# A change to a kernel

A Trainium2 kernel in Tile. Each change is traced through the code before it is run; then its result is given, and at the end why.

## The inputs

From the reference program:

~~~python
D_MODEL = 1024
BATCH = 1
SEQ = 512
DEPTH = 1
POOL_WINDOWS = (2, 4, 8, 16)
POOL_GROUPS = len(POOL_WINDOWS)
POOL_WIDTH = D_MODEL
POOL_GROUP = POOL_WIDTH // POOL_GROUPS
SGU_CHUNK = 128
SGU_WIDTH = D_MODEL
SGU_HEADS = 8
SGU_HEAD_DIM = SGU_WIDTH // SGU_HEADS
N_BRANCHES = 2
IN_WIDTH = POOL_WIDTH + 2 * SGU_WIDTH + N_BRANCHES * D_MODEL
D_FF = 2816
CONV_WIDTH = 3
PLE_DIM = 256
EPS = 1e-6
kernel_name = "hybrid_pool_sgu_convffn_ple"
_drawn_inputs = setup_inputs
def setup_inputs(seed: int = 0) -> dict:
    key = jax.random.key(seed)
    ks = jax.random.split(key, 24)
    f32 = jnp.float32
    L, D = DEPTH, D_MODEL
    def nrm(k, shape, scale):
        return jax.random.normal(k, shape, f32) * scale
    def gain(k, shape):
        return 1.0 + 0.05 * jax.random.normal(k, shape, f32)
    return {
        "x": nrm(ks[0], (BATCH, SEQ, D), 1.0),
        "p": nrm(ks[1], (DEPTH, BATCH, SEQ, PLE_DIM), 1.0),
        "mix_norm": gain(ks[2], (L, D)),
        "w_in": nrm(ks[3], (L, D, IN_WIDTH), D ** -0.5),
        "w_pool": nrm(ks[4], (L, POOL_GROUPS, POOL_GROUP, POOL_GROUP), POOL_GROUP ** -0.5),
        "pool_scale": gain(ks[5], (L, POOL_WIDTH)),
        "sgu_norm": gain(ks[6], (L, SGU_WIDTH)),
        "w_spatial": nrm(ks[7], (L, SGU_HEADS, SGU_CHUNK, SGU_CHUNK), 0.5 * SGU_CHUNK ** -0.5),
        "b_spatial": gain(ks[8], (L, SGU_HEADS, SGU_CHUNK)),
        "w_branch_a": nrm(ks[9], (L, POOL_WIDTH, D), POOL_WIDTH ** -0.5),
        "w_branch_b": nrm(ks[10], (L, SGU_WIDTH, D), SGU_WIDTH ** -0.5),
        "w_out": nrm(ks[11], (L, D, D), D ** -0.5),
        "ffn_norm": gain(ks[12], (L, D)),
        "w_up": nrm(ks[13], (L, D, 2 * D_FF), D ** -0.5),
        "conv_w": nrm(ks[14], (L, CONV_WIDTH, 2 * D_FF), CONV_WIDTH ** -0.5),
        "conv_b": nrm(ks[15], (L, 2 * D_FF), 0.02),
        "w_down": nrm(ks[16], (L, D_FF, D), D_FF ** -0.5),
        "ple_norm": gain(ks[17], (L, D)),
        "w_ple_gate": nrm(ks[18], (L, D, D), D ** -0.5),
        "w_ple": nrm(ks[19], (L, PLE_DIM, D), PLE_DIM ** -0.5),
        "final_norm": gain(ks[20], (D,)),
    }
def setup_inputs(seed=0):
    import zlib
    import numpy as np
    out = dict(_drawn_inputs(seed))
    spreads = {}
    factors = {'sgu_norm': 22.593,
     'b_spatial': 3.796,
     'conv_b': 4.319,
     'ple_norm': 74.622,
     'pool_scale': 4.297,
     'ffn_norm': 3.277}
    for name, (base, spread) in spreads.items():
        noise = np.random.default_rng([zlib.crc32(name.encode()), seed]).standard_normal(out[name].shape)
        drawn = base * np.exp(spread * noise) if base else spread * noise
        out[name] = __import__('jax').numpy.asarray(drawn.astype(out[name].dtype))
    for name, factor in factors.items():
        out[name] = (out[name] * factor).astype(out[name].dtype)
    return out
~~~

## The kernel

This version passes the check below. Lines that stand in the diff are not repeated here, as marked.

~~~python
from contextlib import ExitStack
import concourse.bass as bass
import concourse.tile as tile
from concourse import mybir
from concourse.masks import make_identity
F32 = mybir.dt.float32
F32R = mybir.dt.float32r
AF = mybir.ActivationFunctionType
ALU = mybir.AluOpType
PSUM = bass.MemoryType.PSUM
P = 128
T = 512
H = T // 2
D = 1024
KD = D // P
NT = T // P
FF = 2816
KF = FF // P
HEADS = 8
WINDOWS = (2, 4, 8, 16)
PAD = 16
EPS = 1e-6
# ... lines 23 to 123 stand in the diff
        if scale is None:
            S.copy(b[:, 0, :], src)
            V.tensor_tensor(b[:, 1, :], src, b[:, 0, :].bitcast(F32), op=ALU.subtract)
        else:
# ... lines 128 to 133 stand in the diff
        return pr[:, c + i:c + i + 1]
    ones = const.tile([P, P], F32, name="ones")
    V.memset(ones, 1.0)
    ones_r = const.tile([P, P], F32R, name="ones_r")
    S.copy(ones_r, ones)
    wake = pst.tile([P, P], F32, tag="st", name="wake")
    for _ in range(WAKE):
        PE.matmul(wake, ones, ones, start=True, stop=True)
    ident = const.tile([P, P], F32, name="ident")
    make_identity(nc, ident)
    neghalf = const.tile([P, NT], F32, name="neghalf")
    V.memset(neghalf, -0.5)
    edge = const.tile([P, len(WINDOWS), PAD], F32, name="edge")
    for gi, w in enumerate(WINDOWS):
        for t in range(w - 1):
            G.memset(edge[:, gi, t:t + 1], float(w) / float(t + 1))
    def rstd_of(ss):
        ms = small.tile([P, NT], F32, tag="ms", name="ms")
        V.tensor_scalar(ms, ss, 1.0 / D, EPS, op0=ALU.mult, op1=ALU.add)
        r = small.tile([P, NT], F32, tag="rt", name="rt")
        G.tensor_tensor(r, ms, neghalf, op=ALU.pow)
        return r
    class Norm:
        def __init__(self):
            self.acc = None
        def add(self, x):
            if self.acc is None:
                self.acc = tmp.tile([P, T], F32, tag="acc", name="acc", bufs=2)
                S.activation(self.acc, x, AF.Square)
            else:
                sq = work("sq")
                S.activation(sq, x, AF.Square)
                V.tensor_tensor(self.acc, self.acc, sq, op=ALU.add)
        def token(self):
            ss = pst.tile([P, NT], F32, tag="st", name="ss")
            for b in range(NT):
                PE.matmul(ss[:, b:b + 1], self.acc[:, b * P:(b + 1) * P], ones[:, 0:1], start=True, stop=True)
# ... lines 171 to 327 stand in the diff
        S.activation(cc, z, AF.Identity, scale=col(C_CW, 3 * i + 2), bias=col(C_CB, i))
        V.scalar_tensor_tensor(cc[:, 1:], z[:, :T - 1], col(C_CW, 3 * i + 1), cc[:, 1:],
                               op0=ALU.mult, op1=ALU.add)
        V.scalar_tensor_tensor(cc[:, 2:], z[:, :T - 2], col(C_CW, 3 * i), cc[:, 2:],
                               op0=ALU.mult, op1=ALU.add)
        return cc
    h = []
    for i in range(KF):
        a = conv(2 * i)
        S.activation(a, a, AF.Gelu)
        b = conv(2 * i + 1)
        V.tensor_tensor(a, a, b, op=ALU.mult)
        h.append(split(a))
# ... lines 341 to 420 stand in the diff
    a = {k: np.asarray(v) for k, v in i.items()}
# ... lines 422 to 427 stand in the diff
    up = ft(a["w_up"][0])
    cw, cb = a["conv_w"][0], a["conv_b"][0]
    def pairs(z):
        return np.stack([z[:KF], z[KF:]], 1).reshape(z.shape)
    cwt = pairs(cw.T.reshape(2 * KF, P, 3)).transpose(1, 0, 2).reshape(P, -1)
    cbt = pairs(cb.reshape(2 * KF, P)).T
    par = np.concatenate([cols(a["mix_norm"][0]), cols(a["pool_scale"][0]), cols(a["sgu_norm"][0]),
                          cols(a["ffn_norm"][0]), cols(a["ple_norm"][0]), cwt, cbt], 1)
    o = {
        "xT": a["x"][0].T.reshape(KD, P, T),
        "pT": a["p"][0, 0].T.reshape(2, P, T),
# ... lines 439 to 457 stand in the diff
    return {k: np.ascontiguousarray(o[k]) for k in _ORDER}
def kernel(**inputs):
    import concourse.bacc as bacc
    from concourse.bass_utils import run_bass_kernel_spmd
    arrays = _layout(inputs)
    nc = bacc.Bacc("TRN2", target_bir_lowering=False, num_devices=1)
    args = [nc.dram_tensor(f"in_{n}", arrays[n].shape, F32, kind="ExternalInput").ap() for n in _ORDER]
    out = nc.dram_tensor("out", (NT, P, D), F32, kind="ExternalOutput").ap()
    with tile.TileContext(nc) as tc, ExitStack() as ctx:
        trunk(ctx, tc, *args, out)
    r = run_bass_kernel_spmd(nc, [{f"in_{n}": arrays[n] for n in _ORDER}], core_ids=[0])
    return r.results[0]["out"].reshape(1, T, D)
~~~

## The check

Each version is built for the chip and then run in the instruction-level simulator with its race detector on. The run must end, and the outputs must be finite and agree with the reference within bounds. A version can fail by a data race, a semaphore race, a deadlock, NaN or inf, wrong values, a read of memory that it has not written, or a refusal by the build. The simulator fills memory that was never written with NaN and refuses most reads of bytes that still belong to an earlier tile. Tile gives a tile its slot at its first write; tiles of one tag take their slots in the order in which the code first writes them, while other ready work may be reordered; a deadlock over slots is found when the kernel is built.

## Change 1, to the kernel above

~~~diff
--- before.py
+++ after.py
@@ -23,101 +23,126 @@
 CW = 1024
 AHEAD = 2
 WAKE = 9
+NBLK = 45
+WB = 4
+HK = KD // 2
+LOADS = 4
 C_MIX, C_POOL, C_SGU, C_FFN, C_PLE = (8 * i for i in range(5))
 C_CW = 40
 C_CB = C_CW + 3 * 2 * KF
 NPAR = C_CB + 2 * KF
-def trunk(ctx, tc, xT, pT, wsT, par, bsp, w_p0, w_p1, w_v, w_u, w_ga, w_gb, w_pl,
+def trunk(ctx, tc, xT, pT, wsT, par, bsp, w_u0, w_u1, w_v, w_ga, w_gb, w_p, w_pl,
           w_a, w_b, w_o, w_up, w_dn, w_g, w_ple, gfin, out):
     nc = tc.nc
     const = ctx.enter_context(tc.tile_pool(name="const", bufs=1))
-    wp = ctx.enter_context(tc.tile_pool(name="wp", bufs=3))
-    xp = ctx.enter_context(tc.tile_pool(name="xp", bufs=8))
-    xgp = ctx.enter_context(tc.tile_pool(name="xgp", bufs=8))
-    blk = ctx.enter_context(tc.tile_pool(name="blk", bufs=22))
+    wp = ctx.enter_context(tc.tile_pool(name="wp", bufs=WB))
+    blk = ctx.enter_context(tc.tile_pool(name="blk", bufs=NBLK))
     tmp = ctx.enter_context(tc.tile_pool(name="tmp", bufs=1))
     small = ctx.enter_context(tc.tile_pool(name="small", bufs=2))
-    ps = ctx.enter_context(tc.tile_pool(name="ps", bufs=7, space=PSUM))
     pst = ctx.enter_context(tc.tile_pool(name="pst", bufs=1, space=PSUM))
+    ps = ctx.enter_context(tc.tile_pool(name="ps", bufs=5, space=PSUM))
+    psb = ctx.enter_context(tc.tile_pool(name="psb", bufs=1, space=PSUM))
     V, S, G, PE = nc.vector, nc.scalar, nc.gpsimd, nc.tensor
-    def chunk(src, cols=CW, keep=False, first=False):
-        raw = wp.tile([P, CW], F32, tag="raw", name="raw", bufs=3)
-        pool, th, tl = (blk, "blk", "blk") if keep else (wp, "hi", "lo")
-        hi = pool.tile([P, CW], F32R, tag=th, name="whi")
-        lo = pool.tile([P, CW], F32R, tag=tl, name="wlo")
-        nc.sync.dma_start(raw[:, :cols], src)
+    def block(name, shape=(2, T), dtype=F32):
+        return blk.tile([P, *shape], dtype, tag="blk", name=name)
+    def parts(raw, cols=CW, first=False):
+        hi = wp.tile([P, CW], F32R, tag="hi", name="whi")
+        lo = wp.tile([P, CW], F32R, tag="lo", name="wlo")
         (V.tensor_copy if first else S.copy)(hi[:, :cols], raw[:, :cols])
         V.tensor_tensor(lo[:, :cols], raw[:, :cols], hi[:, :cols].bitcast(F32), op=ALU.subtract)
         return hi, lo
     todo = []
+    loaded = []
     ready = []
+    def load_raw(src):
+        raw = block("raw", (CW,))
+        n = src.shape[-1]
+        nc.sync.dma_start(raw[:, :n], src)
+        return raw
     def plan(src, cols=CW, **kw):
-        todo.append((src, cols, kw))
-    def take(ahead=AHEAD):
-        while todo and len(ready) <= ahead:
-            src, cols, kw = todo.pop(0)
-            ready.append(chunk(src, cols, **kw))
+        got = []
+        todo.append((lambda: got.append(load_raw(src)), lambda: parts(got[0], cols, **kw)))
+    def plan_seven(w):
+        raw = {}
+        def unit(need, dst, kk, add=None):
+            def load():
+                if need:
+                    raw[need, kk] = load_raw(w["abdc".index(need), kk])
+            def cut():
+                t = raw[dst, kk]
+                if add:
+                    V.tensor_tensor(t, t, raw[add, kk], op=ALU.add)
+                return parts(t)
+            todo.append((load, cut))
+        for need, dst, add in (("a", "a", None), ("b", "a", "b"), ("c", "a", "c"), (None, "b", "c"),
+                               ("d", "a", "d"), (None, "d", None), (None, "c", None)):
+            for kk in range(2):
+                unit(need, dst, kk, add)
+    def prepare(loads=LOADS):
+        while todo and len(loaded) < loads:
+            load, cut = todo.pop(0)
+            load()
+            loaded.append(cut)
+        ready.append(loaded.pop(0)())
+    def take(ahead=AHEAD, loads=LOADS):
+        while (todo or loaded) and len(ready) <= ahead:
+            prepare(loads)
         return ready.pop(0)
+    flat = "p k f -> p (k f)"
     for k in range(KD):
-        plan(w_p0[k], 4 * P, first=k > 0)
-    flat = "p k f -> p (k f)"
+        plan(w_u0[k], 4 * P, first=k > 0)
     for f in range(KD - 4):
-        plan(w_p1[f].rearrange(flat))
-    for fh in range(2):
-        for kp in range(KD // 2):
-            plan(w_v[fh, kp].rearrange(flat))
-    for g2 in range(2):
+        plan(w_u1[f].rearrange(flat))
+    plan_seven(w_v)
+    plan_seven(w_ga)
+    plan_seven(w_gb)
+    def plan_map(g2):
         plan(w_pl[g2].rearrange("p g k d -> p (g k d)"))
-    for f in range(KD):
-        plan(w_ga[f].rearrange(flat))
-        plan(w_a[f].rearrange(flat))
-    for f in range(KD):
-        plan(w_u[f].rearrange(flat))
-    for f in range(KD):
-        plan(w_gb[f].rearrange(flat))
-        plan(w_b[f].rearrange(flat))
+    for i in range(KD):
+        plan(w_p[i].rearrange(flat))
+        plan(w_b[i // 4, i % 4].rearrange(flat))
+        if i in (4, 7):
+            plan_map(i // 5)
+    for i in range(KD):
+        plan(w_a[i // 4, i % 4].rearrange(flat))
     for f in range(KD):
         plan(w_o[f].rearrange(flat))
     for i in range(2 * KF):
         plan(w_up[i].rearrange(flat))
     DK = [(k0, min(8, KF - k0)) for k0 in range(0, KF, 8)]
-    for f in range(KD):
+    ORDER = [f for k in range(HK) for f in (k, HK + k)]
+    def plan_down(f, k0, n):
+        plan(w_dn[f, :, k0:k0 + n, :].rearrange(flat), n * P)
+    for f in ORDER[:-2]:
         for k0, n in DK:
-            plan(w_dn[f, :, k0:k0 + n, :].rearrange(flat), n * P)
+            plan_down(f, k0, n)
+    for k0, n in DK:
+        for f in ORDER[-2:]:
+            plan_down(f, k0, n)
     for k in range(2):
         plan(w_ple[k])
-    for k in range(KD):
-        plan(w_g[k], keep=True)
-    def mm3(o, w, a, first, last):
+    plan_seven(w_g)
+    def mm3(o, w, a, first, last, **kw):
         (wh, wl), (ah, al) = w, a
-        PE.matmul(o, wh, ah, start=first, stop=False)
-        PE.matmul(o, wh, al, start=False, stop=False)
-        PE.matmul(o, wl, ah, start=False, stop=last)
+        PE.matmul(o, wh, ah, start=first, stop=False, **kw)
+        PE.matmul(o, wh, al, start=False, stop=False, **kw)
+        PE.matmul(o, wl, ah, start=False, stop=last, **kw)
     def wslice(c, j, n=P):
         return c[0][:, j * n:(j + 1) * n], c[1][:, j * n:(j + 1) * n]
     def act(b, sl=slice(None)):
         return b[:, 0, sl], b[:, 1, sl]
     def work(name):
         return tmp.tile([P, T], F32, tag="work", name=name, bufs=8)
-    def padded(name):
-        t = tmp.tile([P, PAD + T], F32, tag="pad", name=name, bufs=4)
-        G.memset(t[:, :PAD], 0.0)
-        return t
     def bank():
         return ps.tile([P, T], F32, tag="mm", name="mm")
-    def project(chunks, acts):
-        o = bank()
-        n = len(acts)
-        k = 0
-        for c, m in chunks:
-            for j in range(m):
-                mm3(o, wslice(c, j), act(acts[k]), k == 0, k == n - 1)
-                k += 1
+    def proj8(acts, o=None):
+        o = bank() if o is None else o
+        c = take()
+        for k in range(KD):
+            mm3(o, wslice(c, k), act(acts[k]), k == 0, k == KD - 1)
         return o
-    def proj8(acts):
-        return project([(take(), KD)], acts)
     def split(src, scale=None):
-        b = blk.tile([P, 2, T], F32R, tag="blk", name="blk")
+        b = block("blk", (2, T), F32R)
         split_into(b, src, scale)
         return b
     def split_into(b, src, scale=None):
@@ -128,6 +153,8 @@
             S.activation(b[:, 0, :], src, AF.Copy, scale=scale)
             V.scalar_tensor_tensor(b[:, 1, :], src, scale, b[:, 0, :].bitcast(F32),
                                    op0=ALU.mult, op1=ALU.subtract)
+    def later(t, src):
+        V.tensor_copy(t, src)
     pr = const.tile([P, NPAR], F32, name="pr")
     nc.scalar.dma_start(pr[:, :KD], par[:, :KD])
     def col(c, i):
@@ -171,157 +198,275 @@
             return rstd_of(ss)
         def row(self, r):
             rb = pst.tile([P, T], F32, tag="st", name="rb")
-            dh = tmp.tile([P, PAD + T], F32R, tag="pad", name="dh", bufs=4)
-            dl = tmp.tile([P, PAD + T], F32R, tag="pad", name="dl", bufs=4)
+            dh, dl = (tmp.tile([P, T], F32R, tag="work", name=n, bufs=8) for n in ("dh", "dl"))
             for b in range(NT):
                 c = slice(b * P, (b + 1) * P)
                 V.tensor_scalar_mul(dh[:, c], ident, r[:, b:b + 1])
                 V.scalar_tensor_tensor(dl[:, c], ident, r[:, b:b + 1], dh[:, c].bitcast(F32),
                                        op0=ALU.mult, op1=ALU.subtract)
-            PE.matmul(rb, ones_r, dh[:, :T], start=True, stop=False)
-            PE.matmul(rb, ones_r, dl[:, :T], start=False, stop=True)
-            return rb
-        def row_sb(self, r):
-            rb = self.row(r)
+            PE.matmul(rb, ones_r, dh, start=True, stop=False)
+            PE.matmul(rb, ones_r, dl, start=False, stop=True)
             R = tmp.tile([P, T], F32, tag="R", name="R")
             S.copy(R, rb)
             return R
+    seeded = [psb.tile([P, T], F32, tag=f"sd{n}", name="sd") for n in range(2)]
+    def combine(k, s1, s2, E):
+        d = work("d").rearrange("p (a t) -> p a t", a=2)
+        e = work("e").rearrange("p (a t) -> p a t", a=2)
+        E.tensor_tensor(d[:, 0], s1[:, H:], s2[:, H:], op=ALU.subtract)
+        E.tensor_tensor(d[:, 1], d[:, 0], s1[:, :H], op=ALU.subtract)
+        E.tensor_tensor(e[:, 0], s1[:, :H], s1[:, H:], op=ALU.subtract)
+        E.tensor_tensor(e[:, 1], s2[:, :H], d[:, 1], op=ALU.add)
+        o = []
+        for src in (d, e):
+            t = block("cmb", (2, 2, H), F32R)
+            S.copy(t[:, :, 0], src)
+            V.tensor_tensor(t[:, :, 1], src, t[:, :, 0].bitcast(F32), op=ALU.subtract)
+            o.append(t)
+        return o
+    class Operand:
+        def __init__(self, whole, cmb):
+            self.whole, self.cmb = whole, cmb
+        def get(self, c, k, j):
+            if c in ("A11", "A12", "A22"):
+                t, c0 = self.whole[k + (HK if c[2] == "2" else 0)], H if c[1] == "2" else 0
+            else:
+                i = ("D", "S2", "S3", "E").index(c)
+                t, c0 = self.cmb[k][i // 2][:, i % 2], 0
+            return act(t, slice(c0 + j * P, c0 + (j + 1) * P))
+    def seven(op, drain, fill=(), tail=False):
+        fill = list(fill)
+        def product(o, c, first=False):
+            for kk in range(2):
+                w = take()
+                for j in range(2):
+                    for k2 in range(2):
+                        k = 2 * kk + k2
+                        mm3(o[j], op.get(c, k, j), wslice(w, k2, T), first and k == 0, k == HK - 1, skip_group_check=True)
+                if fill:
+                    fill.pop(0)()
+        a, c = [bank() for _ in range(2)], [None] * 2
+        product(a, "A11", first=True)
+        for j in range(2):
+            S.copy(seeded[j], a[j])
+        c = [bank() for _ in range(2)]
+        product(c, "D", first=True)
+        product(seeded, "S2")
+        u = [[work("u") for _ in range(2)] for _ in range(2)]
+        for j in range(2):
+            S.copy(u[0][j], seeded[j])
+        product(seeded, "S3")
+        for j in range(2):
+            S.copy(u[1][j], seeded[j])
+        for j in range(2):
+            V.tensor_tensor(u[1][j], c[j], u[1][j], op=ALU.subtract)
+            drain(1, j, 1, u[1][j], 0)
+        product(seeded, "A22")
+        for j in range(2):
+            drain(1, j, 0, seeded[j], 0)
+        product(a, "A12")
+        for j in range(2):
+            drain(0, j, 0, a[j], 0)
+        if not tail:
+            product(c, "E")
+            for j in range(2):
+                V.tensor_tensor(u[0][j], c[j], u[0][j], op=ALU.subtract)
+                drain(0, j, 1, u[0][j], 0)
+        else:
+            ws = [take() for _ in range(2)]
+            for j, c0, n in ((0, 0, T), (1, 0, H), (1, H, H)):
+                sl = slice(c0, c0 + n)
+                for k in range(HK):
+                    w = [z[:, sl] for z in wslice(ws[k // 2], k % 2, T)]
+                    mm3(c[j][:, sl], op.get("E", k, j), w, False, k == HK - 1, skip_group_check=True)
+                V.tensor_tensor(u[0][j][:, sl], c[j][:, sl], u[0][j][:, sl], op=ALU.subtract)
+                drain(0, j, 1, u[0][j][:, sl], c0)
+        for f in fill:
+            f()
+    def by_token(acts, fh, banks, kps, between=None):
+        for kp in kps:
+            c = take()
+            for b in range(NT):
+                for kk in range(2):
+                    k = 2 * kp + kk
+                    mm3(banks[b], act(acts[k], slice(b * P, (b + 1) * P)), wslice(c, kk, T), k == 0, k == KD - 1)
+    x2 = []
     x = []
     xg = []
     nm = Norm()
-    pool_o = [bank() for _ in range(4)]
+    uo = [bank() for _ in range(4)]
     def load(k):
-        xt = xp.tile([P, T], F32, tag="x", name="x")
-        nc.sync.dma_start(xt, xT[k])
-        x.append(xt)
-    src, cols, kw = todo.pop(0)
-    ready.append(chunk(src, cols, **kw))
+        if k % 2 == 0:
+            x2.append(block("x"))
+        x.append(x2[-1][:, k % 2])
+        nc.sync.dma_start(x[k], xT[k])
+    prepare(1)
     load(0)
     for k in range(KD):
         if k + 1 < KD:
             load(k + 1)
-        xt = x[k]
-        b = xgp.tile([P, 2, T], F32R, tag="xg", name="xg")
-        split_into(b, xt, col(C_MIX, k))
-        c = take(1)
+        b = split(x[k], col(C_MIX, k))
+        c = take(1, 1)
         for f in range(4):
-            mm3(pool_o[f], wslice(c, f), act(b), k == 0, k == KD - 1)
+            mm3(uo[f], wslice(c, f), act(b), k == 0, k == KD - 1)
         if k:
             nm.add(x[k - 1])
         xg.append(b)
     nm.add(x[KD - 1])
     nc.scalar.dma_start(pr[:, KD:], par[:, KD:])
     r_tok = nm.token()
-    pool_o.append(proj8(xg))
-    R = nm.row_sb(r_tok)
-    pool_o.append(proj8(xg))
-    wsm = blk.tile([P, HEADS, P], F32, tag="blk", name="wsm")
-    V.tensor_copy(wsm[:, 0, :1], x[KD - 1][:, :1])
-    nc.scalar.dma_start(wsm, wsT)
-    G.affine_select(wsm, wsm, pattern=[[0, HEADS], [1, P]], compare_op=ALU.is_ge, fill=0.0,
-                    base=0, channel_multiplier=-1)
-    bB = blk.tile([P, HEADS, P], F32, tag="blk", name="bB")
-    V.tensor_copy(bB[:, 0, :1], x[KD - 1][:, :1])
-    nc.scalar.dma_start(bB, bsp.rearrange("(o h) t -> o h t", o=1).to_broadcast([P, HEADS, P]))
-    pooled = []
+    uo.append(proj8(xg))
+    R = nm.row(r_tok)
+    uo.append(proj8(xg, seeded[0]))
+    uo.append(proj8(xg, seeded[1]))
+    uu = [block("u") for _ in range(KD // 2)]
+    cmb = []
+    def half(z, f):
+        return z[f // 2][:, f % 2]
     for f in range(KD):
-        o = pool_o[f] if f < len(pool_o) else proj8(xg)
-        z = padded("z")
-        V.tensor_tensor(z[:, PAD:], o, R, op=ALU.mult)
-        gi = f // 2
-        w = WINDOWS[gi]
-        cur, d = z, 1
-        while d < w:
-            nxt = padded("win")
-            V.tensor_tensor(nxt[:, PAD:], cur[:, PAD:], cur[:, PAD - d:PAD + T - d], op=ALU.add)
-            cur, d = nxt, 2 * d
-        V.tensor_tensor(cur[:, PAD:PAD + w - 1], cur[:, PAD:PAD + w - 1], edge[:, gi, :w - 1], op=ALU.mult)
-        pd = work("pd")
-        V.scalar_tensor_tensor(pd, cur[:, PAD:], 1.0 / w, z[:, PAD:], op0=ALU.mult, op1=ALU.subtract)
-        pooled.append(split(pd))
-    vt = [blk.tile([P, D], F32, tag="blk", name="vt") for _ in range(NT)]
+        o = uo[f] if f < len(uo) else proj8(xg)
+        u = half(uu, f)
+        V.tensor_tensor(u, o, R, op=ALU.mult)
+        S.activation(u, u, AF.Gelu)
+        if f % 2:
+            k = f // 2
+            s = []
+            for i in (k, HK + k):
+                s.append(work("sx"))
+                S.activation(s[-1], x[i], AF.Copy, scale=col(C_MIX, i))
+            cmb.append(combine(k, *s, V))
+    X = Operand(xg, cmb)
+    vt = [block("vt") for _ in range(NT)]
     vss = small.tile([P, 2, NT], F32, tag="vss", name="vss")
-    for fh in range(2):
-        os_ = [bank() for _ in range(NT)]
-        for kp in range(KD // 2):
-            c = take()
-            for b in range(NT):
-                for kk in range(2):
-                    k = 2 * kp + kk
-                    mm3(os_[b], act(xg[k], slice(b * P, (b + 1) * P)), wslice(c, kk, T), k == 0, k == KD - 1)
-        for b in range(NT):
-            vv = vt[b][:, fh * T:(fh + 1) * T]
-            S.activation(vv, os_[b], AF.Gelu, scale=r_tok[:, b:b + 1])
-            sq = work("sqv")
-            S.activation(sq, vv, AF.Square, accum_out=vss[:, fh, b:b + 1])
+    def drain_v(th, j, fh, src, c0):
+        b = 2 * th + j
+        S.activation(vt[b][:, fh], src, AF.Gelu, scale=r_tok[:, b:b + 1])
+        sq = work("sqv")
+        S.activation(sq, vt[b][:, fh], AF.Square, accum_out=vss[:, fh, b:b + 1])
+    seven(X, drain_v)
     vs = small.tile([P, NT], F32, tag="vs", name="vs")
     V.tensor_tensor(vs, vss[:, 0, :], vss[:, 1, :], op=ALU.add)
     rv = rstd_of(vs)
     for b in range(NT):
         V.tensor_scalar_mul(vt[b], vt[b], rv[:, b:b + 1])
+    wsm = block("wsm", (HEADS, P))
+    bB = block("bB", (HEADS, P))
+    for t, src in ((wsm, wsT), (bB, bsp.rearrange("(o h) t -> o h t", o=1).to_broadcast([P, HEADS, P]))):
+        later(t[:, 0, :1], uu[-1][:, 1, :1])
+        nc.scalar.dma_start(t, src)
+    G.affine_select(wsm, wsm, pattern=[[0, HEADS], [1, P]], compare_op=ALU.is_ge, fill=0.0,
+                    base=0, channel_multiplier=-1)
+    def head(f):
+        mx = bank()
+        for n in range(NT):
+            PE.matmul(mx[:, n * P:(n + 1) * P], vt[n].rearrange("p a t -> p (a t)")[:, f * P:(f + 1) * P], wsm[:, f, :],
+                      start=True, stop=True)
+        t_ = work("mx")
+        bb = bB[:, f:f + 1, :].to_broadcast([P, NT, P])
+        by_chunk = "p (n t) -> p n t"
+        V.scalar_tensor_tensor(t_.rearrange(by_chunk, n=NT), mx.rearrange(by_chunk, n=NT), col(C_SGU, f), bb,
+                               op0=ALU.mult, op1=ALU.add)
+        u = half(uu, f)
+        V.tensor_tensor(u, u, t_, op=ALU.mult)
+    def gate(op, fill=()):
+        g = [None] * NT
+        def drain(th, j, fh, src, c0):
+            b = 2 * th + j
+            if g[b] is None:
+                g[b] = block("sg")
+            S.activation(g[b][:, fh], src, AF.Sigmoid, scale=r_tok[:, b:b + 1])
+        seven(op, drain, fill)
+        return g
+    def nothing():
+        pass
+    ga = gate(X, [nothing] * 3 + [(lambda f=f: head(f)) for f in range(HEADS)])
+    gb = gate(X)
+    def pool(f):
+        o = proj8(xg)
+        z = work("z")
+        V.tensor_tensor(z, o, R, op=ALU.mult)
+        gi = f // 2
+        w = WINDOWS[gi]
+        cur, d = z, 1
+        while d < w:
+            nxt = work("win")
+            G.tensor_copy(nxt[:, :d], cur[:, :d])
+            V.tensor_tensor(nxt[:, d:], cur[:, d:], cur[:, :T - d], op=ALU.add)
+            cur, d = nxt, 2 * d
+        V.tensor_tensor(cur[:, :w - 1], cur[:, :w - 1], edge[:, gi, :w - 1], op=ALU.mult)
+        pd = work("pd")
+        V.scalar_tensor_tensor(pd, cur, 1.0 / w, z, op0=ALU.mult, op1=ALU.subtract)
+        return split(pd)
+    su = [split(half(uu, f)) for f in range(KD)]
+    pooled = []
     yp = []
-    for g2 in range(2):
+    def group_maps(g2):
         c = take()
         for gg in range(2):
             g = 2 * g2 + gg
             for dt in range(2):
                 o = bank()
                 for k in range(2):
-                    j = (gg * 2 + k) * 2 + dt
-                    mm3(o, wslice(c, j), act(pooled[2 * g + k]), k == 0, k == 1)
+                    mm3(o, wslice(c, (gg * 2 + k) * 2 + dt), act(pooled[2 * g + k]), k == 0, k == 1)
                 yp.append(split(o, col(C_POOL, 2 * g + dt)))
-    def gate(Rb, acts):
-        o = proj8(acts)
-        gt = work("gt")
-        V.tensor_tensor(gt, o, Rb, op=ALU.mult)
-        S.activation(gt, gt, AF.Sigmoid)
-        return gt
-    A = [blk.tile([P, 2, T], F32, tag="blk", name="A") for _ in range(KD // 2)]
-    for f in range(KD):
-        gt = gate(R, xg)
-        o = proj8(yp)
-        V.tensor_tensor(A[f // 2][:, f % 2, :], o, gt, op=ALU.mult)
-    su = []
-    for f in range(KD):
-        o = proj8(xg)
-        u = work("u")
-        V.tensor_tensor(u, o, R, op=ALU.mult)
-        S.activation(u, u, AF.Gelu)
-        mx = bank()
-        for n in range(NT):
-            PE.matmul(mx[:, n * P:(n + 1) * P], vt[n][:, f * P:(f + 1) * P], wsm[:, f, :], start=True, stop=True)
-        t_ = work("mx")
-        bb = bB[:, f:f + 1, :].to_broadcast([P, NT, P])
-        by_chunk = "p (n t) -> p n t"
-        V.scalar_tensor_tensor(t_.rearrange(by_chunk, n=NT), mx.rearrange(by_chunk, n=NT), col(C_SGU, f), bb,
-                               op0=ALU.mult, op1=ALU.add)
-        V.tensor_tensor(u, u, t_, op=ALU.mult)
-        su.append(split(u))
+    for i in range(KD):
+        pooled.append(pool(i))
+        fh = i // 4
+        if i % 4 == 0:
+            banks = [bank(), bank(), *seeded]
+        by_token(su, fh, banks, [i % 4])
+        if i % 4 == 3:
+            for b in range(NT):
+                V.tensor_tensor(gb[b][:, fh], banks[b], gb[b][:, fh], op=ALU.mult)
+        if i in (4, 7):
+            group_maps(i // 5)
+    for fh in range(2):
+        banks = [bank() for _ in range(NT)] if fh == 0 else [bank(), *seeded, bank()]
+        by_token(yp, fh, banks, range(KD // 2))
+        for b in range(NT):
+            V.tensor_tensor(ga[b][:, fh], banks[b], ga[b][:, fh], op=ALU.mult)
+            V.tensor_tensor(ga[b][:, fh], ga[b][:, fh], gb[b][:, fh], op=ALU.add)
+    x2.clear()
+    x.clear()
+    for k in range(KD):
+        if k % 2 == 0:
+            x2.append(block("x"))
+        x.append(x2[-1][:, k % 2])
+        later(x[k][:, :1], ga[0][:, 0, :1])
+        nc.scalar.dma_start(x[k], xT[k])
     m = []
-    for f in range(KD):
-        gt = gate(R, xg)
-        o = proj8(su)
-        V.tensor_tensor(gt, o, gt, op=ALU.mult)
-        V.tensor_tensor(gt, gt, A[f // 2][:, f % 2, :], op=ALU.add)
-        m.append(split(gt))
+    def turn(fs):
+        for f in fs:
+            tp = bank()
+            for b in range(NT):
+                PE.transpose(tp[:, b * P:(b + 1) * P], ga[b][:, f // 4, f % 4 * P:(f % 4 + 1) * P], ident)
+            m.append(split(tp))
     def residual(f, o, cg, nm=None):
-        xn = x[f]
-        V.tensor_tensor(xn, o, xn, op=ALU.add)
-        b = xgp.tile([P, 2, T], F32R, tag="xg", name="xg")
-        split_into(b, xn, col(cg, f))
+        V.tensor_tensor(x[f], o, x[f], op=ALU.add)
+        b = split(x[f], col(cg, f))
         if nm is not None:
-            nm.add(xn)
+            nm.add(x[f])
         return b
     nm = Norm()
-    xg = [residual(f, proj8(m), C_FFN, nm) for f in range(KD)]
-    def up():
-        return proj8(xg)
-    up_o = [up()]
+    xg = []
+    turn(range(HK))
+    c = [take(), take()]
+    for f in range(2):
+        for k in range(HK):
+            mm3(seeded[f], wslice(c[f], k), act(m[k]), k == 0, False)
+    turn(range(HK, KD))
+    for f in range(2):
+        for k in range(HK, KD):
+            mm3(seeded[f], wslice(c[f], k), act(m[k]), False, k == KD - 1)
+        xg.append(residual(f, seeded[f], C_FFN, nm))
+    for f in range(2, KD):
+        xg.append(residual(f, proj8(m), C_FFN, nm))
+    up_o = [proj8(xg)]
     r_tok = nm.token()
-    up_o.append(up())
-    R = nm.row_sb(r_tok)
+    up_o.append(proj8(xg))
+    R = nm.row(r_tok)
     def conv(i):
-        o = up_o[i] if i < len(up_o) else up()
+        o = up_o[i] if i < len(up_o) else proj8(xg)
         z = work("up")
         V.tensor_tensor(z, o, R, op=ALU.mult)
         cc = work("cc")
@@ -341,80 +486,91 @@
     pp = []
     for k in range(2):
         pt = work("pt")
+        later(pt[:, :1], h[0][:, 0, :1].bitcast(F32))
         nc.scalar.dma_start(pt, pT[k])
-        ph, pl = (tmp.tile([P, PAD + T], F32R, tag="pad", name=n, bufs=4)[:, :T] for n in ("ph", "pl"))
-        S.copy(ph, pt)
-        V.tensor_tensor(pl, pt, ph.bitcast(F32), op=ALU.subtract)
-        pp.append((ph, pl))
-    xg2 = []
-    for f in range(KD):
-        ch = [(take(), n) for _, n in DK]
-        xg2.append(residual(f, project(ch, h), C_PLE))
-    ple = [blk.tile([P, D], F32, tag="blk", name="ple") for _ in range(NT)]
+        pp.append(act(split(pt)))
+    gB = block("gB", (D,))
+    later(gB[:, :1], h[0][:, 0, :1].bitcast(F32))
+    nc.scalar.dma_start(gB, gfin.rearrange("(o f) -> o f", o=1).to_broadcast([P, D]))
+    whole = [None] * KD
+    cmb = []
+    def down(fs):
+        os_ = [bank() for _ in fs]
+        for k0, n in DK:
+            for o in os_:
+                c = take()
+                for k in range(n):
+                    mm3(o, wslice(c, k), act(h[k0 + k]), k0 + k == 0, k0 + k == KF - 1)
+        for f, o in zip(fs, os_):
+            V.tensor_tensor(x[f], o, x[f], op=ALU.add)
+    def operands(k):
+        s = []
+        for i in (k, HK + k):
+            s.append(work("sx"))
+            S.activation(s[-1], x[i], AF.Copy, scale=col(C_PLE, i))
+            whole[i] = split(s[-1])
+        cmb.append(combine(k, *s, V))
+    for f in ORDER[:-2]:
+        down([f])
+        if f >= HK:
+            operands(f - HK)
+    down(ORDER[-2:])
+    operands(HK - 1)
+    ple = [block("ple") for _ in range(NT)]
     c = [take() for _ in range(2)]
-    wg = []
     for b in range(NT):
-        wg += [take(), take()]
         for fh in range(2):
             o = bank()
             for k in range(2):
-                pk = [z[:, b * P:(b + 1) * P] for z in pp[k]]
-                mm3(o, pk, wslice(c[k], fh, T), k == 0, k == 1)
-            S.copy(ple[b][:, fh * T:(fh + 1) * T], o)
-    gB = blk.tile([P, D], F32, tag="blk", name="gB")
-    nc.scalar.dma_start(gB, gfin.rearrange("(o f) -> o f", o=1).to_broadcast([P, D]))
+                mm3(o, [z[:, b * P:(b + 1) * P] for z in pp[k]], wslice(c[k], fh, T), k == 0, k == 1)
+            S.copy(ple[b][:, fh], o)
     def rstd_1(sums):
         ms = small.tile([P, 1], F32, tag="fms", name="fms")
         V.tensor_scalar(ms, sums[0], 1.0 / D, EPS, op0=ALU.mult, op1=ALU.add)
         for s in sums[1:]:
             V.scalar_tensor_tensor(ms, s, 1.0 / D, ms, op0=ALU.mult, op1=ALU.add)
-        r = small.tile([P, 1], F32, tag="fr", name="fr", bufs=4)
+        r = small.tile([P, 1], F32, tag="fr", name="fr", bufs=8)
         G.tensor_tensor(r, ms, neghalf[:, :1], op=ALU.pow)
         return r
+    xt = []
+    r_emb = []
     for b in range(NT):
         tok = slice(b * P, (b + 1) * P)
-        last = b == NT - 1
-        if last:
-            groups = [[(bank(), 0)], [(bank()[:, :H], T)], [(bank()[:, :H], T + H)]]
-        else:
-            groups = [[(bank(), 0), (bank(), T)]]
-        xt = []
+        xt.append(block("xt"))
         xss = small.tile([P, 2], F32, tag="xss", name="xss")
         for fh in range(2):
             tp = bank()
             for j in range(4):
                 PE.transpose(tp[:, j * P:(j + 1) * P], x[4 * fh + j][:, tok], ident)
-            t_ = work("xt")
-            S.copy(t_, tp)
-            S.activation(tp, t_, AF.Square, accum_out=xss[:, fh:fh + 1])
-            xt.append(t_)
-        r_emb = rstd_1([xss[:, 0:1], xss[:, 1:2]])
-        fss = small.tile([P, 3], F32, tag="fss", name="fss")
-        n = 0
-        for group in groups:
-            for k in range(KD):
-                for ob, c0 in group:
-                    w = [z[:, c0:c0 + ob.shape[-1]] for z in wg[k]]
-                    mm3(ob, act(xg2[k], tok), w, k == 0, k == KD - 1)
-            for ob, c0 in group:
-                m = ob.shape[-1]
-                pc = ple[b][:, c0:c0 + m]
-                xc = xt[c0 // T][:, c0 % T:c0 % T + m]
-                S.activation(ob, ob, AF.Sigmoid, scale=r_emb)
-                V.tensor_tensor(pc, ob, pc, op=ALU.mult)
-                V.tensor_tensor(xc, xc, pc, op=ALU.add)
-                S.activation(ob, xc, AF.Square, accum_out=fss[:, n:n + 1])
-                V.tensor_tensor(pc, xc, gB[:, c0:c0 + m], op=ALU.mult)
-                n += 1
-        r = rstd_1([fss[:, i:i + 1] for i in range(n)])
-        for c0 in range(0, D, T):
-            ot = ple[b][:, c0:c0 + T]
-            if c0 and last:
-                S.activation(ot, ot, AF.Copy, scale=r)
-            else:
-                V.tensor_scalar_mul(ot, ot, r)
-            nc.sync.dma_start(out[b, :, c0:c0 + T], ot)
-_ORDER = ["xT", "pT", "wsT", "par", "bsp", "w_p0", "w_p1", "w_v", "w_u", "w_ga", "w_gb", "w_pl",
+            S.copy(xt[b][:, fh], tp)
+            S.activation(tp, xt[b][:, fh], AF.Square, accum_out=xss[:, fh:fh + 1])
+        r_emb.append(rstd_1([xss[:, 0:1], xss[:, 1:2]]))
+    fss = [small.tile([P, 3], F32, tag="fss", name="fss", bufs=NT) for _ in range(NT)]
+    seen = [0] * NT
+    done = [0] * NT
+    def drain_g(th, j, fh, src, c0):
+        b = 2 * th + j
+        n = src.shape[-1]
+        pc = ple[b][:, fh, c0:c0 + n]
+        xc = xt[b][:, fh, c0:c0 + n]
+        S.activation(src, src, AF.Sigmoid, scale=r_emb[b])
+        V.tensor_tensor(pc, src, pc, op=ALU.mult)
+        V.tensor_tensor(xc, xc, pc, op=ALU.add)
+        S.activation(src, xc, AF.Square, accum_out=fss[b][:, seen[b]:seen[b] + 1])
+        V.tensor_tensor(pc, xc, gB[:, fh * T + c0:fh * T + c0 + n], op=ALU.mult)
+        seen[b] += 1
+        done[b] += n
+        if done[b] == D:
+            r = rstd_1([fss[b][:, i:i + 1] for i in range(seen[b])])
+            for g in range(2):
+                ot = ple[b][:, g]
+                if g and b == 1:
+                    S.activation(ot, ot, AF.Copy, scale=r)
+                else:
+                    V.tensor_scalar_mul(ot, ot, r)
+                nc.sync.dma_start(out[b, :, g * T:(g + 1) * T], ot)
+    seven(Operand(whole, cmb), drain_g, tail=True)
+_ORDER = ["xT", "pT", "wsT", "par", "bsp", "w_u0", "w_u1", "w_v", "w_ga", "w_gb", "w_p", "w_pl",
           "w_a", "w_b", "w_o", "w_up", "w_dn", "w_g", "w_ple", "gfin"]
 def _layout(i):
     import numpy as np
@@ -422,6 +578,11 @@
     def ft(w):
         K, F = w.shape
         return w.reshape(K // P, P, F // P, P).transpose(2, 1, 0, 3)
+    def th(w):
+        return w.reshape(KD // 2, 2, P, 2, T).transpose(3, 0, 2, 1, 4)
+    def sv(w):
+        z = w.reshape(2, 2, 2, P, 2, T).transpose(0, 4, 1, 3, 2, 5)
+        return z.reshape(4, 2, P, 2 * T)
     def cols(v):
         return v.reshape(-1, P).T
     w_in = a["w_in"][0]
@@ -439,19 +600,19 @@
         "wsT": a["w_spatial"][0].transpose(2, 0, 1),
         "par": par,
         "bsp": a["b_spatial"][0],
-        "w_p0": w_in[:, :T].reshape(KD, P, T),
-        "w_p1": ft(w_in[:, T:D]),
-        "w_u": ft(w_in[:, D:2 * D]),
-        "w_v": w_in[:, 2 * D:3 * D].reshape(KD // 2, 2, P, 2, T).transpose(3, 0, 2, 1, 4),
-        "w_ga": ft(w_in[:, 3 * D:4 * D]),
-        "w_gb": ft(w_in[:, 4 * D:]),
+        "w_u0": w_in[:, D:D + T].reshape(KD, P, T),
+        "w_u1": ft(w_in[:, D + T:2 * D]),
+        "w_v": sv(w_in[:, 2 * D:3 * D]),
+        "w_ga": sv(w_in[:, 3 * D:4 * D]),
+        "w_gb": sv(w_in[:, 4 * D:]),
+        "w_p": ft(w_in[:, :D]),
         "w_pl": a["w_pool"][0].reshape(2, 2, 2, P, 256).transpose(0, 3, 1, 2, 4),
-        "w_a": ft(a["w_branch_a"][0]),
-        "w_b": ft(a["w_branch_b"][0]),
+        "w_a": th(a["w_branch_a"][0]),
+        "w_b": th(a["w_branch_b"][0]),
         "w_o": ft(a["w_out"][0]),
         "w_up": pairs(up),
         "w_dn": ft(a["w_down"][0]),
-        "w_g": a["w_ple_gate"][0].reshape(KD, P, D),
+        "w_g": sv(a["w_ple_gate"][0]),
         "w_ple": a["w_ple"][0].reshape(2, P, D),
         "gfin": a["final_norm"],
     }
~~~

### Trace

1. The diff in order.
 - Constants: `NBLK = 45`, `WB = 4`, `HK`, `LOADS`.
 - Pools: `xp` and `xgp` go; `wp` gets 4 buffers and `blk` 45; `ps` drops from 7 to 5; `psb` is new, with tags sd0 and sd1.
 - `chunk` becomes `load_raw`/`parts`; raw weights move to tag "blk". `plan_seven`, `prepare` and `take` form the new queue.
 - `padded` (tag "pad") goes. `row` takes dh and dl from "work" and writes R.
 - `combine`, `Operand`, `seven` and `by_token` are new: a seven-product block multiply.
 - The u, v, gate, pool, branch, out, down and final stages are reordered onto them.
 - `_layout`: `sv` and `th` give new weight orders.

2. PSUM first. `pst` has tag "st" with bufs=1, largest tile [128,512] F32 = 2 KiB, so one bank. `ps` has 5 and `psb` has two tags of one each. 1 + 5 + 2 = 8 banks, the whole of PSUM. This closes.

3. Is the block algebra right? In `sv`, the reshape and transpose give index 0 = B11, 1 = B12, 2 = B21, 3 = B22. `"abdc".index(need)` maps a, b, d, c to 0, 1, 2, 3, so d = B21 and c = B22. The units deliver, in order: B11; B11+B12; B11+B12+B22; B12+B22; the sum of all four; B21; B22.
 In `combine`, s1 is the first K half and s2 the second, and columns from H on are the second token half. So D = A21-A22, S2 = D-A11, S3 = A11-A21, E = A12+S2.
 The second half-output is `c - u[1]` = D(B11+B12) - A11·B11 - S2(B11+B12+B22) - S3(B12+B22). The B11 terms cancel; B12 keeps A21 and B22 keeps A22. That is C22, drained as (1, j, 1).
 Adding A22 times the sum to `seeded` leaves A21·B11 + A22·B21, drained as (1, j, 0). `a` plus A12·B21 is C11. `c` plus E·B22 minus `u[0]` leaves A11·B12 + A12·B22. All four quadrants agree.

4. Order of weights against products: `seven` consumes A11, D, S2, S3, A22, A12, E, two chunks each (14), and `plan_seven` queues 7 × 2 = 14. In `product`, kk=1, k2=1 gives k = 3 = HK-1, and `wslice(w, k2, T)` takes 512 of the 1024 columns. The counts agree.

5. `S.copy(seeded[j], a[j])` seeds a bank by ScalarE, and `product(seeded, "S2")` then runs with start=False. The Trainium skill (PSUM) says engine writes neither set nor clear the written bits, and a nonzero seed is added to only where the bit is set. Who set them? `uo.append(proj8(xg, seeded[0]))` and the same for `seeded[1]` write all 512 columns by matmul beforehand. Later `by_token` and the half-open groups on `seeded` write full columns too, though the gate calls come before those. A start=True matmul over the whole bank sets every column again, so bits are set at each seed. In the tail, `seven(Operand(whole, cmb), ...)` follows the same rule. This closes.

6. Now SBUF, since `blk` doubled and raw tiles moved in. The bytes per partition are formed from the pools.
 Every `block` shape is (2, T), (CW,), (2, 2, H), (HEADS, P) or (D,): 1024 four-byte elements, 4096 bytes each.
 - blk: 45 × 4096 = 184320.
 - wp: tags "hi" and "lo", 4 each: 8 × 4096 = 32768.
 - tmp: work 8 × 2048 = 16384; acc 2 × 2048 = 4096; R 2048; together 22528.
 - const: ones, ones_r, ident 3 × 512 = 1536; pr, with NPAR = 172 + 44 = 216, 864; edge 256; neghalf 16; together 2672 before padding.
 - small: a few hundred bytes at least.
 Without const and small the sum is 239616 bytes.

7. The limit. The Trainium skill (SBUF) gives 224 KiB active per partition = 229376 bytes, and about 208 KiB = 212992 after the descriptor scratch. 239616 exceeds the usable figure by about 26,800 bytes and even the physical figure by 10240.

8. Is the arithmetic sound against the passing kernel? There: wp 9 × 4096 = 36864; xp 16384; xgp 32768; blk 90112; tmp 16384 + 8448 + 4096 + 2048 = 30976. The sum is 207104, plus 2672 and small, about 210 KB, just under the usable figure of about 208 KiB. So the same way of counting puts the passing version inside and this one outside. The change removes xp 16384, xgp 32768, pad 8448 and a net 4096 from wp, in all 61696, and adds 23 slots, 94208: net +32512. The two totals differ by the same 32512.

9. Could fewer than 45 slots be reserved? Tiles of one tag share `bufs` slots, and `blk` has a single tag "blk", so the pool's extent is 45 slots. The program creates far more than 45 such tiles. The branch stage alone holds xg 8, su 8, ga 4, gb 4, pooled and yp up to 8 more, with raw chunks in flight, so the large number is really wanted and not an unused ceiling.

10. Remaining places, briefly. The window sum writes `nxt[:, :d]` by GpSimd copy and `nxt[:, d:]` by VectorE, so all 512 columns are written before the next read, and GpSimd touches only SBUF here. The `later` writes give wsm, bB, x and gB a first write that depends on earlier data, and the DMA then covers the whole slice. `row` writes all four column slices of dh and dl before the matmuls. `drain_g` with tail: for b = 0 and 1, `seen` reaches at most 3, within fss [P, 3]. The `fr` ring has 8 buffers for 8 values. `plan_map` for i = 4 and 7 queues after w_p and w_b of that i, matching `pool(i)`, `by_token`, `group_maps`. No other fault appears.

11. Weighing: the algebra, the weight order and the PSUM budget hold. The SBUF budget does not: 239616 bytes for three pools alone against about 208 KiB usable, beyond the 229376 physical as well. Space is settled at build time and does not depend on any schedule, so it comes before any run. The forecast is that the build refuses the kernel for lack of SBUF space.

Verdict before the run: the build refuses it (chance of passing: 4 in 100).

### Result

The version was refused by the build.

~~~text
ValueError: Not enough space for pool "blk" with 180 kb per partition, max_allocated=0 in MemoryType.SB. There was 173.21875 kb per partition left
  Pool allocated at kernel.py:39
  line 627, in kernel: with tile.TileContext(nc) as tc, ExitStack() as ctx:
~~~

## Trying a fix

Steps 6 and 7 found it: pool "blk" asks 180 kb, 45 slots of 4096 bytes, against 173.21875 kb left, from which `tmp` and `small` must still come. 37 slots fit; three early `operands` calls beside `h` force 45, so they must follow the last `down`.

~~~diff
--- before.py
+++ after.py
@@ -24,5 +24,5 @@
 AHEAD = 2
 WAKE = 9
-NBLK = 45
+NBLK = 37
 WB = 4
 HK = KD // 2
@@ -513,8 +513,7 @@
     for f in ORDER[:-2]:
         down([f])
-        if f >= HK:
-            operands(f - HK)
     down(ORDER[-2:])
-    operands(HK - 1)
+    for k in range(HK):
+        operands(k)
     ple = [block("ple") for _ in range(NT)]
     c = [take() for _ in range(2)]
~~~

37 slots take 148 kb; `tmp` takes 22 and `small` about 0.75, leaving over 2 kb. The new risk is a slot deadlock. The fullest point is the last `conv`: `x` 4, `xg` 8, `h` 21 and 4 raws, exactly 37. The down stage needs 33, the gate stage 34, the pool stage 33 and the final product 31. It should pass, unless the refusal hid a fault elsewhere. Chance of passing: 77 in 100.

The patched version passed the check.

The run confirms that 37 slots build and that no slot deadlock and no other fault that the check sees follows; the patched version was not run on a chip. The patch cures the fault. In the code it gives up placing three `operands` calls before the remaining `down` work. "so they must follow the last `down`" is too strong: by the count, one call adds 4 slots to the 33 of the down stage, exactly 37, though no run shown tries it.

## Why change 1 failed

A pool reserves, for each of its tags, `bufs` slots of the tag's largest tile, and that extent must fit in what the pools opened before it leave; the rule comes from tile pools and the build's message. Lowering `NBLK` until the pool fits serves if no point of the code holds more live tiles than slots. Before the change, `blk` had 22 slots, and `x` and `xg` had pools of their own.

On a chip. The build refuses this version, so no program exists and nothing reaches a chip.

The trace in hindsight. Steps 6 and 7 decided it, and the sums of step 8 recount. The build reports the shortage earlier than step 6 sums it, at `blk`, before `tmp` is counted.

Step 9's "the large number is really wanted and not an unused ceiling" does not follow from the branch stage. Its list is 8 + 8 + 4 + 4 + 8 = 32, about 36 with 4 raws, which fits 37. The stage that reaches 45 is the last `down`: `x` 4, `h` 22, `pp` 2, `gB` 1, three `operands` calls 12 and raws 4.

The patched version, which keeps `seven`, `sv` and the `seeded` seeding, supports steps 2 to 5 in the simulator.

To carry over. When a change moves buffers into one shared pool and raises its `bufs`, multiply each tag's slots by its largest tile, add the other pools, and compare with about 208 KiB per partition. To cut the slots, find the stage with the most live tiles and delay loads or work there that allocates more of them. Then recount the other stages, since another may now be the fullest, as the last `conv` is here.
